# A change to a kernel

A Trainium2 kernel in raw Bass. Each change is traced through the code before it is run; then its result is given, and at the end why.

## The inputs

From the reference program:

~~~python
D_MODEL = 2048
BATCH = 1
SEQ = 256
DEPTH = 1
RET_HEADS = 4
RET_HEAD_DIM = 256
RET_WIDTH = RET_HEADS * RET_HEAD_DIM
RET_CHUNK = 128
RET_ROPE_THETA = 10000.0
MOBA_HEADS = 8
MOBA_HEAD_DIM = 128
MOBA_WIDTH = MOBA_HEADS * MOBA_HEAD_DIM
MOBA_BLOCK = 256
MOBA_TOPK = 3
MOBA_Q_CHUNK = 64
ROPE_THETA = 500000.0
ROT_DIM = MOBA_HEAD_DIM // 4
D_FF = 5632
CONV_WIDTH = 3
EPS = 1e-6
IN_SIZES = (RET_WIDTH, RET_WIDTH, RET_WIDTH, RET_WIDTH,
            MOBA_WIDTH, MOBA_WIDTH, MOBA_WIDTH,
            D_MODEL, D_MODEL)
IN_TOTAL = sum(IN_SIZES)
BRANCH_WIDTH = 1024
N_BRANCH = 3
A_HEADS = 8
A_KV_HEADS = 2
A_HEAD_DIM = 128
A_WIDTH = A_HEADS * A_HEAD_DIM
IDX_HEADS = 16
IDX_DIM = 64
TOPK_MAX = 256
IDX_SCALE = (IDX_DIM ** -0.5) * (IDX_HEADS ** -0.5)
A_SCALE = A_HEAD_DIM ** -0.5
B_HEADS = 8
B_Q_RANK = 512
B_KV_RANK = 256
B_NOPE = 128
B_ROPE = 64
B_QK_DIM = B_NOPE + B_ROPE
B_V = 128
B_WIDTH = B_HEADS * B_V
B_SCALE = B_QK_DIM ** -0.5
ROPE_THETA_2 = 10000.0
def setup_inputs(seed=0):
    out = dict(first_inputs(seed))
    for name, value in second_inputs(seed + 1).items():
        if name != "x":
            out[name + "_2"] = value
    return out
def setup_inputs(seed=0):
    import zlib
    import numpy as np
    out = dict(_drawn_inputs(seed))
    spreads = {}
    factors = {'ret_norm_w': 3.061,
     'conv_b': 6.304,
     'norm_g_2': 5.932,
     'mem_norm_g_2': 8.0,
     'a_q_norm_g_2': 8.0,
     'a_k_norm_g_2': 8.0,
     'b_q_lat_norm_g_2': 8.0,
     'b_kv_lat_norm_g_2': 8.0,
     'b_q_norm_g_2': 8.0,
     'b_k_norm_g_2': 8.0,
     'c_q_norm_g_2': 8.0,
     'c_k_norm_g_2': 8.0}
    for name, (base, spread) in spreads.items():
        noise = np.random.default_rng([zlib.crc32(name.encode()), seed]).standard_normal(out[name].shape)
        drawn = base * np.exp(spread * noise) if base else spread * noise
        out[name] = __import__('jax').numpy.asarray(drawn.astype(out[name].dtype))
    for name, factor in factors.items():
        out[name] = (out[name] * factor).astype(out[name].dtype)
    return out
~~~

## The kernel

This version passes the check below. Parts that the changes do not touch are left out, as marked.

~~~python
from contextlib import ExitStack
import concourse.bass as bass
import numpy as np
from concourse import mybir
F32 = mybir.dt.float32
F32R = mybir.dt.float32r
I32 = mybir.dt.int32
ALU = mybir.AluOpType
ACT = mybir.ActivationFunctionType
AX_X = mybir.AxisListType.X
ds = bass.ds
P = 128
D = 2048
S = 256
T = S // P
# ... lines 16 to 24 left out
W = 1024
# ... lines 26 to 31 left out
CAUS = 3 * P
# ... lines 33 to 49 left out
MOBA0, RET0, C0, A0, B0, HEADS = 0, 8, 12, 16, 24, 32
# ... lines 51 to 61 left out
NCON = _columns(CON, ("ident", P), ("eps", 32), ("half", 32), ("mask", CAUS), ("rcos", S), ("rsin", S),
                ("mcos", 64), ("msin", 64), ("freq", 32), ("lo", 1), ("hi", 1), ("hpi", 1))
def make_constants():
    c = np.zeros((P, NCON + 4 * CAUS), np.float32)
# ... lines 66 to 72 left out
    decay = np.zeros((P, 4, CAUS))
# ... lines 74 to 87 left out
    put("mcos", np.cos(a).reshape(P, -1))
    put("msin", np.sin(a).reshape(P, -1))
# ... lines 90 to 102 left out
class At:
    def __init__(self, base, i=0, per=0):
        self.base, self.i, self.per = base, i, per
    def count(self, k=0):
        return self.base + k + self.i * self.per if self.per else self.base + k
    def slot(self, k):
        return (self.base + k) % RING
    def turn(self, k):
        n = (self.base + k) // RING
        return n + self.i * (self.per // RING) if self.per else n
class Chain:
    def __init__(self, wait, sem):
        self.wait, self.sem, self.total, self.k, self.i, self.per = wait, sem, 0, 0, 0, 0
    def link(self, ins):
        self.k += 1
        ins.then_inc(self.sem, 1)
        self.wait(self.sem, self.total + self.k + self.i * self.per if self.per else self.total + self.k)
    def enter(self, i, per):
        self.total, self.k, self.i, self.per = self.total + self.k, 0, i, per
    def leave(self, n):
        assert self.k == self.per, (self.k, self.per)
        self.total, self.k, self.i, self.per = self.total + n * self.per, 0, 0, 0
def build(nc, x_in, mem_in, w_stream, params, final_w, pos_pack, constants, out):
    with ExitStack() as ctx:
        def sem(name):
            return ctx.enter_context(nc.semaphore(name))
# ... lines 129 to 134 left out
        def sb(name, shape, dt, at):
            return nc.alloc_sbuf_tensor_at(name, shape, dt, offset=at)
        KB = 1024
        at_x, at_ht, at_pa, at_pb, at_u2 = take(16 * KB), take(32 * KB), take(36 * KB), take(16 * KB), take(16 * KB)
        at_u0, at_u1 = take(16 * KB), take(16 * KB)
# ... lines 140 to 142 left out
        PAC = sb("PAC", [P, 8, T, CH], F32, at_pa)
        PB = sb("PB", [P, T, D], F32, at_pb)
        ROWS = sb("ROWS", [P, T, D], F32, at_pa)
        MEMR = sb("MEMR", [P, T, D], F32, at_pa + 16 * KB)
        MEMT = sb("MEMT", [P, KT, 2, S], F32R, at_pb)
        MQKV = sb("MQKV", [P, T, 3 * W], F32, at_pb)
        MERGED = {"merged1": sb("MERGED1", [P, T, D], F32, at_pb), "merged2": sb("MERGED2", [P, T, D], F32, at_pa + 20 * KB)}
        at_sgx = take(16 * KB)
# ... lines 151 to 153 left out
        U = [sb("U0", [P, 8, 2, S], F32R, at_u0), sb("U1", [P, 8, 2, S], F32R, at_u1),
             sb("U2", [P, 8, 2, S], F32R, at_u2)]
        ACTT = sb("ACTT", [P, FT, 2, S], F32R, at_u0)
        FINALW = sb("FINALW", [P, D], F32, at_u0 + 8 * KB)
        FU = sb("FU", [P, FT, S + 2], F32, at_u1)
        FC = sb("FC", [P, FT, S], F32, at_u1 + 4160)
        FY = sb("FY", [P, 2, S], F32, at_u1 + 4160 + 4 * KB)
        FA = sb("FA", [P, FT, S], F32, at_pa + 16 * KB)
        FP = sb("FP", [P, FT, S], F32, at_pa + 20 * KB)
        DECAY = sb("DECAY", [P, 4, CAUS], F32, at_u2 + 8 * KB)
        CKV = sb("CKV", [P, T, 2 * W], F32, at_sgx)
        JUNK = sb("JUNK", [P, T, D], F32, at_u1)
        BIAS = sb("BIAS", [P, REL_HEADS, CAUS], F32, at_u2)
        LATT = sb("LATT", [P, 6, 2, S], F32R, at_sgx + 4 * KB)
        SG = {"merge_moba": sb("SG_MOBA", [P, T, CH], F32, at_u2), "merge_c": sb("SG_C", [P, T, CH], F32, at_u2 + 12 * KB),
              "merge_a": sb("SG_A", [P, T, CH], F32, at_pa + 12 * KB)}
        TMP = sb("TMP", [P, T, CH], F32, at_pa + 16 * KB)
        SQQ = sb("SQQ", [P, T, 1536], F32, at_x)
        SQK = sb("SQK", [P, T, 8, P], F32, at_pa + 12 * KB)
        QK = sb("QK", [P, 2, T, 256], F32, at_x)
        QKT = sb("QKT", [P, 2, 2, S], F32, at_x + 4 * KB)
        SC = sb("SC", [P, 512], F32, at_x + 8 * KB)
# ... lines 176 to 181 stand in the diff
        DI = sb("DI", [P, 8, P], I32, at_x)
        OH = sb("OH", [P, 2, 8, P], F32R, at_x + 4 * KB)
        BE = sb("BE", [32, 8, P], F32, at_x + 12 * KB)
        RAW = sb("RAW", [P, RING, GK, CH], F32, take(16 * KB))
        WH = sb("WH", [P, RING, GK, CH], F32R, take(16 * KB))
        WL = sb("WL", [P, RING, GK, CH], F32R, take(16 * KB))
        CONST = sb("CONST", [P, NCON], F32, take(4 * NCON // 32 * 32 + 32))
        PARAM = sb("PARAM", [P, NPAR], F32, take(4 * NPAR // 32 * 32 + 32))
        POSI = sb("POSI", [P, 2], I32, take(32))
        ROPE = sb("ROPE", [P, 2, 2, T, 32], F32, take(1024))
        JK = sb("JK", [P, 256], F32, take(1024))
# ... lines 193 to 198 left out
        RS = sb("RS", [P, 2], F32, take(32))
        RI = sb("RI", [P, 2], F32, take(32))
        M8 = sb("M8", [P, T, 8], F32, take(64))
        assert cursor[0] <= nc.sbuf_usable_end
        PS = ctx.enter_context(nc.psum_tensor("PS", [P, 8, 512], F32))
        bias_scratch = nc.dram_tensor("bias_scratch", (32, 3, 32, P), F32, kind="Internal").ap()
        x_scratch = nc.dram_tensor("x_scratch", (S, D), F32, kind="Internal").ap()
        def con(name, rows=P):
            o, n = CON[name]
            return CONST[0:rows, o:o + n]
        def par(name, k=0, n=1):
            o = k + PAR[name][0]
            return PARAM[:, ds(o, n)]
        def gate_chunk(col):
            return SGX[:, ds(col * T, T * CH)].rearrange("p (t n) -> p t n", t=T)
        ident = con("ident")
        IK, IW, KV_LAT, KPE = slice(0, 64), 64, slice(80, 336), slice(336, 400)
        PB_KV, PB_Z, PB_KPE = slice(512, 768), 768, slice(768 + W, 768 + W + 64)
# ... lines 217 to 245 left out
        tr_hi = sem("tr_hi")
        tr_lo = sem("tr_lo")
        qk_raw = sem("qk_raw")
        qk_ms = sem("qk_ms")
        qk_fixed = sem("qk_fixed")
        qk_tr = sem("qk_tr")
        qkt_ready = sem("qkt_ready")
# ... lines 253 to 258 stand in the diff
        o_ms = sem("o_ms")
        o_rstd = sem("o_rstd")
        o_rows = sem("o_rows")
        ot_done = sem("ot_done")
        ot_hi = sem("ot_hi")
        head_out = sem("head_out")
        gate_ready = sem("gate_ready")
        merged_ready = sem("merged_ready")
# ... lines 267 to 305 left out
        MOBA = dict(d=[128], causal=True, dv=128, scale=128 ** -0.5, u=1)
# ... lines 307 to 322 left out
        def _(sp):
# ... lines 324 to 326 left out
            for g in range(RING):
                cols = slice(g * CH, (g + 1) * CH)
                sp.dma_start(X[:, :, cols], rows(x_in)[:, :, cols]).then_inc(x_first[g], 16)
                load(g, ds(g, 1), g)
            with sp.Fori(1, GROUPS // RING) as r:
                for s in range(RING):
                    sp.wait_ge(lo_split, r * RING + (s + 1 - RING))
                    load(None, ds(r * RING + s, 1), s)
            for g in range(GROUPS // RING * RING, GROUPS):
                sp.wait_ge(lo_split, g + 1 - RING)
                load(g, ds(g, 1), g % RING)
        @block.gpsimd
        def _(pool):
            def hold(sem, value):
                pool.wait_ge(sem, value)
                pool.sem_inc(pool_held, 1)
            ch = Chain(hold, pool_chain)
            link = ch.link
            def rstd(n, ready, done_sem, value, ms=MS):
                hold(ready, value)
                link(pool.tensor_tensor(ms[:, 0:n], ms[:, 0:n], con("eps")[:, 0:n], ALU.add))
                ins = pool.tensor_tensor(ms[:, 0:n], ms[:, 0:n], con("half")[:, 0:n], ALU.pow)
                if done_sem is None:
# ... lines 350 to 352 left out
            def rotate(x1, x2, cos, sin, t1, t2, last_sem):
                link(pool.tensor_tensor(t1, x2, sin, ALU.mult))
                link(pool.tensor_tensor(t2, x1, sin, ALU.mult))
                link(pool.tensor_tensor(x1, x1, cos, ALU.mult))
                link(pool.tensor_tensor(x2, x2, cos, ALU.mult))
                link(pool.tensor_tensor(x1, x1, t1, ALU.subtract))
                pool.tensor_tensor(x2, x2, t2, ALU.add).then_inc(last_sem, 1)
            hold(con_loaded, 16)
# ... lines 361 to 376 stand in the diff
            tmp = JK[:, 0:256].rearrange("p (t d) -> p t d", t=T)
            with pool.Fori(0, 4) as h:
                ch.enter(h, 2 * 5 + 1 + 1)
                H = At(RET0, h, 1)
                hold(qk_tr, H.count(1))
                for a in range(2):
                    x1 = PA[:, :, ds(h * 256 + a * W, P)]
                    x2 = PA[:, :, ds(h * 256 + (a * W + P), P)]
                    y1, y2 = QK[:, a, :, 0:P], QK[:, a, :, P:256]
                    link(pool.tensor_tensor(y1, x1, cos, ALU.mult))
                    link(pool.tensor_tensor(tmp, x2, sin, ALU.mult))
                    link(pool.tensor_tensor(y1, y1, tmp, ALU.subtract))
                    link(pool.tensor_tensor(y2, x2, cos, ALU.mult))
                    link(pool.tensor_tensor(tmp, x1, sin, ALU.mult))
                    ins = pool.tensor_tensor(y2, y2, tmp, ALU.add)
                    if a:
                        ins.then_inc(qk_fixed, 1)
                    else:
                        link(ins)
                hold(o_ms, At(0, h, 1).count(1))
                link(pool.tensor_tensor(MS[:, 0:2], MS[:, 0:2], con("eps")[:, 0:2], ALU.add))
                pool.tensor_tensor(MS[:, 0:2], MS[:, 0:2], con("half")[:, 0:2], ALU.pow).then_inc(o_rstd, 1)
            ch.leave(4)
            hold(head_out, RET0 + 4 + 1)
            hold(pos_loaded, 32)
            with pool.Fori(0, NCH) as i:
                for seg in range(3):
                    hold(dist_used, At(seg + 1, i, 3).count())
                    q = POSB[:, ds(i * 8 + (32 if seg else 0), 8)].unsqueeze(2).broadcast_to([P, 8, P])
# ... lines 406 to 411 left out
            hold(x_stored, 16 * NCH)
            hold(prod_free, 2 + PROD0["a_proj"])
            with pool.Fori(0, 4) as h:
                ch.enter(h, 3)
                hold(qk_tr, At(C0, h, 1).count(1))
                link(pool.tensor_copy(QK[:, 0], PB[:, :, ds(h * 256, 256)]))
                pool.tensor_copy(QK[:, 1], CKV[:, :, ds(h * 256, 256)]).then_inc(qk_raw, 1)
                rstd(4, qk_ms, None, At(0, h, 1).count(1))
                f = QK[:].rearrange("p a t d -> p (a t) d")
                pool.tensor_tensor(f, f, MS[:, 0:4].unsqueeze(2).broadcast_to([P, 4, 256]), ALU.mult).then_inc(qk_fixed, 1)
            ch.leave(4)
            hold(prod_free, 2 + PROD0["b_proj"])
            hold(head_out, C0 + 4 + 1)
            link(pool.tensor_copy(QK[:, 1, :, 0:64], PAC[:, 7, :, IK]))
            pool.tensor_copy(QK[:, 1, :, 64:P], PAC[:, 7, :, IK]).then_inc(idx_fixed, 1)
            with pool.Fori(0, 2) as i:
                for p in range(4):
                    hold(idx_tr, At(1 + p, i, 4).count())
                    src = PAC[:, ds(i + 5, 1), :, p * P:(p + 1) * P].rearrange("p a t d -> p (a t) d")
                    pool.tensor_copy(QK[:, 0, :, 0:P], src).then_inc(idx_fixed, 1)
            def inverse_roots(ms):
                eps, half = [con(n)[:, 0:ms.shape[1] * ms.shape[2]].rearrange("p (t h) -> p t h", t=ms.shape[1])
# ... lines 434 to 436 left out
            hold(lat_ms, 1)
            link(pool.tensor_tensor(MS[:, 0:4], MS[:, 0:4], con("eps")[:, 0:4], ALU.add))
            pool.tensor_tensor(MS[:, 0:4], MS[:, 0:4], con("half")[:, 0:4], ALU.pow).then_inc(lat_rstd, 1)
            hold(a_ms, 1)
            inverse_roots(MST[:, 0])
            inverse_roots(MST[:, 1, :, 0:2])
            hold(sel_ready, 2)
            with pool.Fori(0, 2) as kv:
                for r in range(4):
                    hold(qk_tr, At(A0 + r, kv, 4).count(1))
                    q = PAC[:, ds(kv, 1), :, r * P:(r + 1) * P].rearrange("p a t d -> p (a t) d")
                    if r == 0:
                        pool.tensor_tensor(QK[:, 1, :, 0:P], PAC[:, 2, :, ds(kv * P, P)],
                                           MST[:, 1, :, ds(kv, 1)].broadcast_to([P, T, P]), ALU.mult)
                    pool.tensor_tensor(QK[:, 0, :, 0:P], q, MST[:, 0, :, ds(kv * 4 + r, 1)].broadcast_to([P, T, P]),
                                       ALU.mult).then_inc(qk_fixed, 1)
            hold(bq_ms, 1)
            hold(rope_ready, 1)
            inverse_roots(MST[:, 0])
            hold(bk_ms, 1)
            link(pool.tensor_tensor(MST[:, 1], MST[:, 1], MS[:, 4:6].unsqueeze(2).broadcast_to([P, T, 8]), ALU.add))
            inverse_roots(MST[:, 1])
            with pool.Fori(0, 8) as h:
                ch.enter(h, 1 + 1 + 5)
                hold(qk_tr, At(B0, h, 1).count(1))
                q_rms, k_rms = MST[:, 0, :, ds(h, 1)], MST[:, 1, :, ds(h, 1)]
                pool.tensor_tensor(QK[:, 0, :, 0:192], QB[:, :, ds(h * 192, 192)], q_rms.broadcast_to([P, T, 192]), ALU.mult)
                pool.tensor_tensor(QK[:, 1, :, 0:P], KVB[:, :, ds(h * 256, P)], k_rms.broadcast_to([P, T, P]), ALU.mult)
                link(pool.tensor_tensor(QK[:, 1, :, P:192], PB[:, :, PB_KPE], k_rms.broadcast_to([P, T, 64]), ALU.mult))
                f = QK[:, :, :, P:192]
                gains = par("brope", 0, 128).rearrange("p (a d) -> p a d", a=2).unsqueeze(2).broadcast_to([P, 2, T, 64])
                link(pool.tensor_tensor(f, f, gains, ALU.mult))
                t = JK[:, 0:256].rearrange("p (z a t d) -> p z a t d", z=2, a=2, t=T)
                rotate(QK[:, :, :, P:P + 32], QK[:, :, :, P + 32:P + 64], ROPE[:, 0], ROPE[:, 1], t[:, 0], t[:, 1], qk_fixed)
            ch.leave(8)
        @block.tensor
        def _(pe):
# ... lines 474 to 504 left out
            def product_loop(name, iters, parts, steps=None, first=0):
                with pe.Fori(first, iters) as i:
# ... lines 507 to 526 left out
            def head_transpose(br, H, parts):
                pe.wait_ge(qk_fixed, H.count(1))
                pe.wait_ge(head_out, H.count(1))
                for a in range(parts):
                    for c, n in enumerate(br["d"]):
                        for t in range(T):
                            ins = pe.transpose(PS[0:n, 4 + a, c * S + t * P:c * S + (t + 1) * P],
                                               QK[:, a, t, c * P:c * P + n], ident)
                ins.then_inc(qk_tr, 1)
            def head_scores(br, H):
                pe.wait_ge(qkt_ready, H.count(1))
                last = len(br["d"]) - 1
                if br is RET:
                    for s, cols in enumerate((slice(0, S), slice(S, CAUS))):
                        for c in range(2):
                            ins = pe.matmul(PS[:, 6, cols], QKT[:, 1, c, s * P:(s + 1) * P], QKT[:, 0, c, s * P:S],
                                            start=c == 0, stop=c == last)
                    ins.then_inc(scores, 1)
                    pe.sem_inc(pt_done, 1)
                    return
                col = 0
                for t in range(T):
                    keys = (t + 1) * P if br["causal"] else S
                    for c, n in enumerate(br["d"]):
                        ins = pe.matmul(PS[:, 6, col:col + keys], QKT[0:n, 0, c, t * P:(t + 1) * P],
                                        QKT[0:n, 1, c, 0:keys], start=c == 0, stop=c == last)
                    col += keys
                ins.then_inc(scores, 1)
            def head_probs(br, H):
                pe.wait_ge(probs, H.count(1))
# ... lines 557 to 562 stand in the diff
                blocks = ([[0], [1, 2]] if br["causal"] else [[0, 1], [2, 3]])
                for t in range(T):
                    for s, b in enumerate(blocks[t]):
                        ins = pe.matmul(PS[:, 4, t * dv:(t + 1) * dv], PT[:, b * P:(b + 1) * P], v(s),
                                        start=s == 0, stop=s == len(blocks[t]) - 1)
                ins.then_inc(pv_done, 1)
            def head_output(br, H):
                pe.wait_ge(o_rows, H.count(1))
                for c in range(br["dv"] // P):
                    for t in range(T):
                        ins = pe.transpose(PS[:, 5, c * S + t * P:c * S + (t + 1) * P], OF[:, t, c * P:(c + 1) * P], ident)
                ins.then_inc(ot_done, 1)
            def head_steps(br, H, v, at=(0, 1, 3, 4, 6), parts=2):
                return dict(zip(at, (lambda: head_transpose(br, H, parts), lambda: head_scores(br, H), lambda: head_probs(br, H),
                                     lambda: head_values(br, H, v), lambda: head_output(br, H))))
            pe.sem_inc(qk_tr, 1)
            pe.sem_inc(idx_tr, 1)
            pe.sem_inc(bias_done, 2)
# ... lines 581 to 601 left out
            warm_up(9)
            pe.wait_ge(con_loaded, 16)
            first_group()
            arriving = as_it_arrives("h1", X)
            for q in range(1, GD):
                arriving(q)
                rows_product(At(0), 0, q, q, GD, HT)
            product(At(0), At(1), GD, GD, HT)
# ... lines 610 to 619 stand in the diff
                if p in st:
                    st[p]()
            product_loop("merge_moba", NCH, [(GD, HT), (GW, U[1])], ret_step)
            def bias_step(i, p):
                if p not in BIAS_AT:
                    return
                k = At(BIAS_AT.index(p), i, len(BIAS_AT))
                pe.wait_ge(onehot, k.count(1))
# ... lines 628 to 667 left out
            def ffn_up(g, u, j, before=None, products_before=None):
# ... lines 669 to 672 left out
                for q in range(GD):
                    if before:
                        before(q)
                    def body(slot):
                        late = q == 0 and products_before is not None
# ... lines 678 to 716 left out
            with pe.Fori(0, FB - 1) as b:
# ... lines 718 to 732 left out
            def c_step(i, p):
                st = head_steps(CMEM, At(C0, i, 1), lambda s: CKV[:, s, ds(i * 256 + W, 256)], (4, 6, 9, 11, 14))
# ... lines 735 to 763 left out
            def a_step(i, p):
                r = p // 6
                st = head_steps(ASP, At(A0 + r, i, 4), lambda s: PAC[:, 2, s, ds(i * P + 256, P)], (0, 1, 3, 4, 5),
# ... lines 767 to 777 left out
            def b_step(i, p):
                r = p // 6
                h = i * 2 + r
                st = head_steps(BLA, At(B0 + r, i, 2), lambda s: KVB[:, s, ds(h * 256 + P, P)], (0, 1, 3, 4, 5))
# ... lines 782 to 808 left out
        def _(act):
            ch = Chain(act.wait_ge, act_chain)
            link = ch.link
            def split(g, j):
# ... lines 813 to 815 left out
                act.activation(WH[:, g.slot(j)], RAW[:, g.slot(j)], ACT.Copy).then_inc(hi_split, 1)
            def evacuate(n, end, dst):
                act.wait_ge(group_used, end)
                pair = 2 * (n.base % 2)
                act.activation(dst, PS[:, pair:pair + 2, :], ACT.Copy).then_inc(prod_free, 1)
            def evacuations(name, g, i, p, per_iter, dst, func=ACT.Copy, x_scale=False):
                if p % GD == GD - 1:
# ... lines 823 to 826 left out
                    o = dst(i * (per_iter * CH) + c * CH if n.per else c * CH)
# ... lines 828 to 835 left out
            def project(name, iters, dst, steps=None, links=0, first=0, func=ACT.Copy):
                with act.Fori(first, iters) as i:
                    ch.enter(i, links)
                    g = At(GROUP0[name], i, 2 * GD)
                    for p in range(2 * GD):
                        split(g, p + RING)
                        evacuations(name, g, i, p, 2, dst, func, name in ("moba_proj", "ret_proj", "gates_ret"))
                        if steps:
                            steps(i, p)
                ch.leave(iters - first)
            def mean_squares(pairs, scale, done, junk=None):
                for n, (src, acc) in enumerate(pairs):
                    o = junk if junk is not None else PS[:, 4:8, :].rearrange("p b n -> p (b n)")
# ... lines 849 to 852 left out
            def transposed(name, dst, ks, gain):
                for k in ks:
                    at = TR[name] + k
                    act.wait_ge(tr_done, at + 1)
                    act.activation(dst[:, k, 0, :], PS[:, 4 + at % 4, 0:S], ACT.Copy,
                                   scale=par(gain, k) if gain else 1.0).then_inc(tr_hi, 1)
            def head_transpose(br, H, gains, parts=2):
                act.wait_ge(qk_tr, H.count(2))
                for a in range(parts):
                    whole = len(set(br["d"])) == 1 and not gains
                    for c, n in enumerate([P] if whole else br["d"]):
                        w = S * len(br["d"]) if whole else S
                        dst = QKT[:, a].rearrange("p c s -> p (c s)")[0:n, c * S:c * S + w]
                        ins = act.activation(dst, PS[0:n, 4 + a, c * S:c * S + w], ACT.Copy,
                                             scale=par(gains[a], c) if gains and c < PAR[gains[a]][1] else 1.0)
                ins.then_inc(qkt_ready, 1)
            def head_exp(br, H, M):
                act.wait_ge(maxima, M.count(1))
                cut = P if br["causal"] else S
                end = CAUS if br["causal"] else 2 * S
                act.activation(PR[:, 0:cut], SC[:, 0:cut], ACT.Exp, bias=NM[:, 0:1], accum_out=RS[:, 0:1])
                act.activation(PR[:, cut:end], SC[:, cut:end], ACT.Exp, bias=NM[:, 1:2], accum_out=RS[:, 1:2]).then_inc(probs, 1)
            def head_probs(br, H):
                act.wait_ge(pt_done, H.count(1))
                n = CAUS if br["causal"] else 512
                act.activation(PT[:, 0:n], PS[:, 7, 0:n], ACT.Copy).then_inc(pt_ready, 1)
# ... lines 879 to 887 stand in the diff
                act.wait_ge(qk_raw, N.count(1))
                d = sum(br["d"])
                mean_squares([(QK[:, a, t, 0:d], MS[:, 2 * a + t:2 * a + t + 1]) for a in range(2) for t in range(T)],
                             float(d) ** -0.5, qk_ms, JK[:, 0:d])
            def head_steps(br, H, M, h, gains=None, at=(0, 1, 3, 6), parts=2):
                return dict(zip(at, (lambda: head_transpose(br, H, gains, parts), lambda: head_exp(br, H, M),
                                     lambda: head_probs(br, H), lambda: head_output(br, H, h))))
            act.dma_start(CONST[:, 0:NFIRST], constants[:, 0:NFIRST]).then_inc(con_loaded, 16)
            act.dma_start(PARAM[:, 0:KT], params[:, 0:KT]).then_inc(attn_loaded, 16)
            act.sem_inc(prod_free, 2)
            act.wait_ge(warm_ready, 1)
            act.activation(JK[:, 0:2], JK[:, 0:2], ACT.Copy)
            act.sem_inc(bias_copied, 1)
            act.sem_inc(bias_stored, 16)
            act.sem_inc(idx_relu, 1)
# ... lines 903 to 909 left out
            for p in range(2 * GD):
# ... lines 911 to 925 left out
                if p in (GD + 3, 2 * GD - 1):
# ... lines 927 to 929 left out
                    scaled_by_x(MQKV[:, :, c * CH:(c + 1) * CH], 2 * c, ACT.Copy).then_inc(prod_free, 1)
            act.wait_ge(par_loaded, 16)
            act.activation(REL[:, 0, :], par("rel", 0, 32), ACT.Copy).then_inc(rel_hi, 1)
            act.wait_ge(ang_ready, 1)
            act.wait_ge(tables_loaded, 16)
            for a in range(2):
                act.activation(ROPE[:, 1, a], ANG[:, 0], ACT.Sin)
                ins = act.activation(ROPE[:, 0, a], ANG[:, 1], ACT.Sin, scale=-1.0, bias=con("hpi"))
            ins.then_inc(rope_ready, 1)
# ... lines 939 to 945 stand in the diff
            act.wait_ge(prod_free, 2 + PROD0["merge_moba"])
            act.activation(PA[:, :, 3 * W:4 * W], PA[:, :, 3 * W:4 * W], ACT.Silu).then_inc(gate_ready, 1)
            def merge(name, iters, chunks, links=0, steps=None):
                per = chunks * (GD + GW)
                with act.Fori(0, iters) as i:
                    ch.enter(i, links)
                    g = At(GROUP0[name], i, per)
                    for p in range(per):
# ... lines 954 to 966 left out
                ch.leave(iters)
            def ret_step(i, p):
                H = At(RET0, i, 1)
                if p == 4:
                    head_transpose(RET, H, None)
                elif p == 7:
                    act.wait_ge(pv_done, H.count(1))
                    mean_squares([(PS[:, 4, t * 256:(t + 1) * 256], MS[:, t:t + 1]) for t in range(T)], 1 / 16.0, o_ms, JK[:])
                elif p == 10:
                    head_output(RET, H, i)
# ... lines 977 to 979 left out
            def bias_step(i, p):
# ... lines 981 to 986 left out
                act.activation(BE[:].rearrange("p (b q) s -> p b (q s)", b=2), PS[0:32, 4:6, :], ACT.Copy).then_inc(bias_copied, 1)
                act.wait_ge(bias_copied, k.count(2))
                act.dma_start(bias_scratch[:, s % 3, ds(i * 16 + s // 3 * 8, 8), :], BE[:]).then_inc(bias_stored, 16)
# ... lines 990 to 1031 left out
            def up_copy(u, end, f, tile):
# ... lines 1033 to 1035 left out
                act.activation(FC[:, f, :], PS[:, 4 * (u.base % 2) + f, 0:S], ACT.Copy).then_inc(ffn_copied, 1)
# ... lines 1037 to 1039 left out
            def block_hi(blk, end):
                act.wait_ge(ffn_prod, blk.count(1))
                if end is not None:
                    act.wait_ge(group_used, end)
                act.activation(ACTT[:, :, 0, :], FP[:], ACT.Copy).then_inc(ffn_hi, 1)
# ... lines 1045 to 1056 left out
            with act.Fori(0, FB - 1) as b:
# ... lines 1058 to 1097 left out
            act.activation(PB[:, :, W:2 * W], PB[:, :, W:2 * W], ACT.Silu).then_inc(gate_ready, 1)
# ... lines 1099 to 1104 left out
            with act.Fori(0, 4) as i:
                ch.enter(i, 3)
                g = At(GROUP0["a_proj"], i, 2 * GD)
                for p in range(2 * GD):
                    split(g, p + RING)
                    if p % GD == GD - 1:
                        c = p // GD
                        dst = PAC[:, ds(i * 2 + c, 1)].rearrange("p a t n -> p (a t) n")
# ... lines 1113 to 1122 left out
            def index_step(p):
                if p % 2 and p // 2 < PAIRS:
# ... lines 1125 to 1127 left out
                    act.activation(QKT[:, 0, 0, :], PS[:, 4, 0:S], ACT.Copy).then_inc(idx_ready, 1)
                elif p % 2 == 0 and 0 < p // 2 <= PAIRS:
# ... lines 1130 to 1133 left out
                    act.activation(PR[:, 0:CAUS], PS[:, 7, 0:CAUS], ACT.Relu).then_inc(idx_relu, 1)
# ... lines 1135 to 1155 left out
            act.sem_inc(a_ms, 1)
# ... lines 1157 to 1162 left out
            def latent_steps(p):
                if p == 2:
                    act.activation(PB[:, :, PB_Z:PB_Z + W], PB[:, :, PB_Z:PB_Z + W], ACT.Silu).then_inc(gate_ready, 1)
# ... lines 1166 to 1201 left out
            def b_step(i, p):
                r = p // 6
                st = head_steps(BLA, At(B0 + r, i, 2), At(20 + r, i, 2), i * 2 + r, ("bqn", "bkn"), (0, 1, 3, 5))
# ... lines 1205 to 1228 left out
        def _(dve):
            ch = Chain(dve.wait_ge, dve_chain)
            link = ch.link
# ... lines 1232 to 1235 left out
            def stream(name, iters, per, steps=None, first=0):
                with dve.Fori(first, iters) as i:
# ... lines 1238 to 1241 left out
            def scaled_rows(dst, src, t, gain=None, cols=slice(0, D), inv=MS):
                if gain is None:
                    return dve.tensor_scalar(dst[:, t, cols], src[:, t, cols], inv[:, t:t + 1], None, ALU.mult)
                return dve.scalar_tensor_tensor(out=dst[:, t, cols], in0=src[:, t, cols], scalar=MS[:, t:t + 1],
                                                in1=gain, op0=ALU.mult, op1=ALU.mult)
# ... lines 1247 to 1252 left out
            def transposed(name, dst, ks, gain):
                for k in ks:
                    at = TR[name] + k
                    dve.wait_ge(tr_hi, at + 1)
                    hi, ps = dst[:, k, 0, :].bitcast(F32), PS[:, 4 + at % 4, 0:S]
                    if gain:
                        ins = dve.scalar_tensor_tensor(out=dst[:, k, 1, :], in0=ps, scalar=par(gain, k), in1=hi,
                                                       op0=ALU.mult, op1=ALU.subtract)
                    else:
                        ins = dve.tensor_tensor(dst[:, k, 1, :], ps, hi, ALU.subtract)
                    ins.then_inc(tr_lo, 1)
            def head_scores(br, H, M, h):
                dve.wait_ge(scores, H.count(1))
                if br is RET:
                    dve.tensor_tensor(PT[:, 0:CAUS], PS[:, 6, 0:CAUS], DECAY[:, ds(h, 1), :].rearrange("p a n -> p (a n)"),
                                      ALU.mult).then_inc(pt_ready, 1)
                    dve.sem_inc(probs, 1)
                    return
                if br["causal"]:
                    mask = BIAS[:, ds(h, 1), :].rearrange("p a n -> p (a n)") if br is ASP else con("mask")
                    link(dve.scalar_tensor_tensor(out=SC[:, 0:CAUS], in0=PS[:, 6, 0:CAUS], scalar=br["scale"], in1=mask,
                                                  op0=ALU.mult, op1=ALU.add))
                    cut, end = P, CAUS
                else:
                    link(dve.tensor_scalar(SC[:], PS[:, 6, :], br["scale"], None, ALU.mult))
                    cut, end = S, 2 * S
                dve.tensor_reduce(NM[:, 0:1], SC[:, 0:cut], AX_X, ALU.max, negate=True)
                dve.tensor_reduce(NM[:, 1:2], SC[:, cut:end], AX_X, ALU.max, negate=True).then_inc(maxima, 1)
            def head_values(br, H, gate):
                dv = br["dv"]
                if br is RET:
                    dve.wait_ge(o_rstd, At(H.base - RET0, H.i, H.per).count(1))
                    inv = MS
                else:
                    dve.wait_ge(probs, H.count(1))
                    link(dve.reciprocal(RI[:], RS[:]))
                    inv = RI
                dve.wait_ge(pv_done, H.count(1))
                for t in range(T):
                    o, ps = OF[:, t, 0:dv], PS[:, 4, t * dv:(t + 1) * dv]
                    if gate is None:
                        ins = dve.tensor_scalar(o, ps, inv[:, t:t + 1], None, ALU.mult)
                    else:
# ... lines 1296 to 1308 stand in the diff
                    else:
                        ins = dve.tensor_tensor(lo, ps, hi, ALU.subtract)
                ins.then_inc(head_out, 1)
            def head_steps(br, H, M, h, gate=None, at=(1, 4, 6)):
                return dict(zip(at, (lambda: head_scores(br, H, M, h), lambda: head_values(br, H, gate),
                                     lambda: head_output(br, H, h))))
            dve.memset(JK[:, 0:2], 0.0)
            dve.memset(U[1][:, 0, :, :].bitcast(F32), 0.0).then_inc(warm_ready, 1)
            for s, n in ((head_out, 1), (dist_used, 1), (idx_sum, 1), (ffn_free, 2)):
                dve.sem_inc(s, n)
# ... lines 1319 to 1332 left out
            posf = RI
            link(dve.tensor_copy(posf[:], POSI[:]))
            for t in range(T):
                link(dve.tensor_scalar(ANG[:, 0, t], con("freq"), posf[:, t:t + 1], None, ALU.mult))
# ... lines 1337 to 1339 left out
            turns = JK[:, 0:T * 32]
            link(dve.tensor_scalar(turns_i, ang, float(1 / (2 * np.pi)), None, ALU.mult))
            link(dve.tensor_copy(turns, turns_i))
            for part in (6.28125, 0.0019340515136718750, 1.2556659146770e-06):
                link(dve.scalar_tensor_tensor(out=ang, in0=turns, scalar=-part, in1=ang, op0=ALU.mult, op1=ALU.add))
            link(dve.tensor_scalar(ang, ang, 3.1415925, -3.1415925, ALU.min, ALU.max))
            dve.scalar_tensor_tensor(out=mag, in0=ang, scalar=-1.0, in1=ang, op0=ALU.mult, op1=ALU.max).then_inc(ang_ready, 1)
            stream("moba_proj", 3, 2 * GD, first=1)
            with dve.Fori(0, 4) as i:
                ch.enter(i, 4)
# ... lines 1350 to 1358 stand in the diff
            def merge(name, iters, chunks, merged, links=0, steps=None):
                add = name == "merge_a"
                per = chunks * (GD + GW)
                with dve.Fori(0, iters) as i:
                    ch.enter(i, links)
                    g = At(GROUP0[name], i, per)
                    for p in range(per):
                        split(g, p + RING)
# ... lines 1367 to 1369 left out
                        if r == GD + GW - 1:
# ... lines 1371 to 1373 left out
                            ps = PS[:, 2 * (n.base % 2):2 * (n.base % 2) + 2, :]
                            m = merged[:, :, ds(i * (chunks * CH) + b * CH, CH)]
                            dve.tensor_tensor(TMP[:] if add else m, ps, SG[name][:], ALU.mult).then_inc(prod_free, 1)
# ... lines 1377 to 1379 left out
                ch.leave(iters)
            def ret_step(i, p):
                st = head_steps(RET, At(RET0, i, 1), None, i, lambda t: PA[:, t, ds(i * 256 + 3 * W, 256)], (5, 8, 10))
# ... lines 1383 to 1385 left out
            def bias_step(i, p):
# ... lines 1387 to 1392 left out
                link(dve.tensor_scalar(hot, DI[:], con("lo"), None, ALU.is_ge))
                dve.scalar_tensor_tensor(out=hot, in0=DI[:], scalar=con("hi"), in1=hot.bitcast(F32), op0=ALU.is_lt,
                                         op1=ALU.mult).then_inc(onehot, 1)
                dve.wait_ge(onehot, k.count(1))
                dve.sem_inc(dist_used, 1)
            with dve.Fori(0, 2) as i:
                ch.enter(i, len(BIAS_AT))
# ... lines 1400 to 1402 left out
            ch.leave(2)
            def up_chunk(name, merged, c):
# ... lines 1405 to 1407 left out
                ps = PS[:, 2 * (n % 2):2 * (n % 2) + 2, :]
                gated = gate_chunk(c * CH)
                dve.tensor_tensor(gated, ps, gated, ALU.mult).then_inc(prod_free, 1)
# ... lines 1411 to 1448 left out
            def up_sums(u, tile):
# ... lines 1450 to 1453 left out
                dve.sem_inc(ffn_free, 1)
            def conv(f, tile, feature, silu_done):
                z, y = FU[:, f, :], FY[:, f % 2, :]
                if silu_done is not None:
                    dve.wait_ge(ffn_silu, silu_done)
                link(dve.tensor_scalar(y, z[:, 2:S + 2], par("conv", feature * 4 + 2), par("conv", feature * 4 + 3),
                                       ALU.mult, ALU.add))
                link(dve.scalar_tensor_tensor(out=y, in0=z[:, 1:S + 1], scalar=par("conv", feature * 4 + 1), in1=y,
                                              op0=ALU.mult, op1=ALU.add))
                dve.scalar_tensor_tensor(out=y, in0=z[:, 0:S], scalar=par("conv", feature * 4), in1=y,
                                         op0=ALU.mult, op1=ALU.add).then_inc(ffn_conv, 1)
            def b_tile(f, tile, feature, silu_done):
                conv(f, tile, feature, silu_done)
                dve.wait_ge(ffn_conv, tile.count(1))
                ins = dve.tensor_tensor(FP[:, f, :], FA[:, f, :], FY[:, f % 2, :], ALU.mult)
# ... lines 1469 to 1523 left out
            dve.sem_inc(x_done, 1)
# ... lines 1525 to 1561 left out
            for p in range(3 * GD):
                split(At(GROUP0["b_proj"]), p + RING)
                if p % 2 and 3 <= p < TOPK_AT:
# ... lines 1565 to 1572 left out
                    dve.sem_inc(idx_sum, 1)
# ... lines 1574 to 1634 left out
            for p in range(NCH * GD):
# ... lines 1636 to 1645 left out
                elif p % GD == GD - 1:
                    link(residual("out2", p))
                    dve.sem_inc(prod_free, 1)
                    dve.sem_inc(out_ready, 1)
# ... lines 1650 to 1745 left out
~~~

## The check

Each version is built for the chip and then run in the instruction-level simulator with its race detector on. The run must end, and the outputs must be finite and agree with the reference within bounds. A version can fail by a data race, a semaphore race, a deadlock, NaN or inf, wrong values, a read of memory that it has not written, or a refusal by the build. The simulator fills memory that was never written with NaN and refuses most reads of bytes that still belong to an earlier tile.

## Change 1, to the kernel above

~~~diff
--- before.py
+++ after.py
@@ -176,6 +176,7 @@
         PR = sb("PR", [P, 512], F32, at_x + 10 * KB)
         PT = sb("PT", [P, 512], F32, at_x + 12 * KB)
         OF = sb("OF", [P, T, 256], F32, at_x + 14 * KB)
+        VH = sb("VH", [P, 2, T, P], F32, at_u2)
         POSB = sb("POSB", [P, POSN], I32, at_u2 + 4 * KB)
         ANG = sb("ANG", [P, 2, T, 32], F32, at_u1)
         ANGI = sb("ANGI", [P, T * 32], I32, at_u1 + KB)
@@ -253,6 +254,7 @@
         scores = sem("scores")
         maxima = sem("maxima")
         probs = sem("probs")
+        probs_scaled = sem("probs_scaled")
         pt_done = sem("pt_done")
         pt_ready = sem("pt_ready")
         pv_done = sem("pv_done")
@@ -361,16 +363,18 @@
             rstd(2, norm_ms, norm_rstd, 1, XR)
             hold(tables_loaded, 16)
             hold(prod_free, 2 + 6)
-            with pool.Fori(0, 8) as h:
-                ch.enter(h, 7)
-                H = At(MOBA0, h, 1)
-                hold(qk_tr, H.count(1))
-                link(pool.tensor_copy(QK[:, 0, :, 0:P], MQKV[:, :, ds(h * P, P)]))
-                link(pool.tensor_copy(QK[:, 1, :, 0:P], MQKV[:, :, ds(h * P + W, P)]))
-                v = JK[:, 0:128].rearrange("p (z a t d) -> p z a t d", z=2, a=2, t=T)
-                tab = [con(n).rearrange("p (a t d) -> p a t d", a=2, t=T) for n in ("mcos", "msin")]
-                rotate(QK[:, :, :, 0:16], QK[:, :, :, 16:32], tab[0], tab[1], v[:, 0], v[:, 1], qk_fixed)
-            ch.leave(8)
+            with pool.Fori(0, 4) as i:
+                ch.enter(i, 2 * 8)
+                for r in range(2):
+                    h = i * 2 + r
+                    hold(qk_tr, At(MOBA0 + r, i, 2).count(1))
+                    link(pool.tensor_copy(QK[:, 0, :, 0:P], MQKV[:, :, ds(h * P, P)]))
+                    link(pool.tensor_copy(QK[:, 1, :, 0:P], MQKV[:, :, ds(h * P + W, P)]))
+                    link(pool.tensor_copy(VH[:, r], MQKV[:, :, ds(h * P + 2 * W, P)]))
+                    v = JK[:, 0:128].rearrange("p (z a t d) -> p z a t d", z=2, a=2, t=T)
+                    tab = [con(n).rearrange("p (a t d) -> p a t d", a=2, t=T) for n in ("mcos", "msin")]
+                    rotate(QK[:, :, :, 0:16], QK[:, :, :, 16:32], tab[0], tab[1], v[:, 0], v[:, 1], qk_fixed)
+            ch.leave(4)
             hold(prod_free, 2 + 6 + 4)
             cos = con("rcos").rearrange("p (t d) -> p t d", t=T)
             sin = con("rsin").rearrange("p (t d) -> p t d", t=T)
@@ -557,6 +561,15 @@
                 for b in range(3 if br["causal"] else 4):
                     ins = pe.transpose(PS[:, 7, b * P:(b + 1) * P], PR[:, b * P:(b + 1) * P], ident)
                 ins.then_inc(pt_done, 1)
+            def moba_probs(H, M):
+                pe.wait_ge(probs_scaled, M.count(1))
+                head_probs(MOBA, H)
+            def moba_output(H, r):
+                pe.wait_ge(pt_ready, H.count(1))
+                pe.matmul(PS[:, 4, 0:S], VH[:, r, 0], PT[:, 0:S], start=True, stop=False)
+                ins = pe.matmul(PS[:, 4, P:S], VH[:, r, 1], PT[:, S:CAUS], start=False, stop=True)
+                ins.then_inc(ot_done, 1)
+                pe.sem_inc(pv_done, 1)
             def head_values(br, H, v):
                 pe.wait_ge(pt_ready, H.count(1))
                 dv = br["dv"]
@@ -610,10 +623,15 @@
             product_loop("moba_proj", 3, [(GD, HT)] * 2, first=1)
             def moba_step(i, p):
                 for r in range(2):
-                    h = i * 2 + r
-                    st = head_steps(MOBA, At(MOBA0 + r, i, 2), lambda s: MQKV[:, s, ds(h * P + 2 * W, P)], (2, 3, 5, 6, 7))
-                    if p - 8 * r in st:
-                        st[p - 8 * r]()
+                    H = At(MOBA0 + r, i, 2)
+                    if p - 8 * r == 2:
+                        head_transpose(MOBA, H, 2)
+                    elif p - 8 * r == 3:
+                        head_scores(MOBA, H)
+                    elif p - 8 * r == 5:
+                        moba_probs(H, At(r, i, 2))
+                    elif p - 8 * r == 6:
+                        moba_output(H, r)
             product_loop("ret_proj", 4, [(GD, HT)] * 2, moba_step)
             def ret_step(i, p):
                 st = head_steps(RET, At(RET0, i, 1), lambda s: PA[:, s, ds(i * 256 + 2 * W, 256)], (4, 5, None, 7, 10))
@@ -879,9 +897,10 @@
             def head_output(br, H, h):
                 act.wait_ge(ot_done, H.count(1))
                 nd = br["dv"] // P
+                bank = 4 if br is MOBA else 5
                 for c in range(nd):
                     dst = U[br["u"]][:, ds(h * nd + c, 1), 0, :]
-                    ins = act.activation(dst, PS[:, 5:6, c * S:(c + 1) * S], ACT.Copy,
+                    ins = act.activation(dst, PS[:, bank:bank + 1, c * S:(c + 1) * S], ACT.Copy,
                                          scale=par("ret", h * nd + c) if br is RET else 1.0)
                 ins.then_inc(ot_hi, 1)
             def head_squares(br, N):
@@ -939,7 +958,7 @@
             project("moba_proj", 3, lambda c: MQKV[:, :, ds(c, CH)], first=1)
             def moba_step(i, p):
                 for r in range(2):
-                    st = head_steps(MOBA, At(MOBA0 + r, i, 2), At(r, i, 2), i * 2 + r, None, (2, 3, 5, 7))
+                    st = head_steps(MOBA, At(MOBA0 + r, i, 2), At(r, i, 2), i * 2 + r, None, (2, 3, 5, 6))
                     if p - 8 * r in st:
                         st[p - 8 * r]()
             project("ret_proj", 4, lambda c: PA[:, :, ds(c, CH)], moba_step)
@@ -1296,13 +1315,20 @@
                         ins = dve.scalar_tensor_tensor(out=o, in0=ps, scalar=inv[:, t:t + 1], in1=gate(t),
                                                        op0=ALU.mult, op1=ALU.mult)
                 ins.then_inc(o_rows, 1)
+            def moba_scale(H):
+                dve.wait_ge(probs, H.count(1))
+                link(dve.reciprocal(RI[:], RS[:]))
+                dve.tensor_scalar(PR[:, 0:P], PR[:, 0:P], RI[:, 0:1], None, ALU.mult)
+                dve.tensor_scalar(PR[:, P:CAUS], PR[:, P:CAUS], RI[:, 1:2], None, ALU.mult).then_inc(probs_scaled, 1)
+                dve.sem_inc(o_rows, 1)
             def head_output(br, H, h):
                 dve.wait_ge(ot_hi, H.count(1))
                 nd = br["dv"] // P
+                bank = 4 if br is MOBA else 5
                 for c in range(nd):
                     u = U[br["u"]]
                     hi, lo = u[:, ds(h * nd + c, 1), 0, :].bitcast(F32), u[:, ds(h * nd + c, 1), 1, :]
-                    ps = PS[:, 5:6, c * S:(c + 1) * S]
+                    ps = PS[:, bank:bank + 1, c * S:(c + 1) * S]
                     if br is RET:
                         ins = dve.scalar_tensor_tensor(out=lo, in0=ps, scalar=par("ret", h * nd + c), in1=hi,
                                                        op0=ALU.mult, op1=ALU.subtract)
@@ -1350,9 +1376,13 @@
                 for p in range(2 * GD):
                     split(At(GROUP0["ret_proj"], i, 2 * GD), p + RING)
                     for r in range(2):
-                        st = head_steps(MOBA, At(MOBA0 + r, i, 2), At(r, i, 2), i * 2 + r, None, (3, 6, 7))
-                        if p - 8 * r in st:
-                            st[p - 8 * r]()
+                        H = At(MOBA0 + r, i, 2)
+                        if p - 8 * r == 3:
+                            head_scores(MOBA, H, At(r, i, 2), i * 2 + r)
+                        elif p - 8 * r == 4:
+                            moba_scale(H)
+                        elif p - 8 * r == 6:
+                            head_output(MOBA, H, i * 2 + r)
             ch.leave(4)
             dve.wait_ge(gate_ready, 1)
             dve.wait_ge(decay_loaded, 16)
~~~

### Trace

1. Hunks in order.
- SBUF: adds `VH`, [P, 2, T, P] F32, at `at_u2`. That is 2·2·128·4 = 2048 bytes and takes no new space.
- Semaphores: adds `probs_scaled`.
- Pool: the MoBA loop goes from 8 trips to 4 trips of 2 heads. It gains a copy of V into `VH[:, r]`, and the chain length per trip becomes 16.
- PE: adds `moba_probs` and `moba_output` (bank 4, `ot_done`, `pv_done`). `moba_step` now runs at steps 2, 3, 5, 6.
- ACT: `head_output` picks bank 4 for MOBA, and its step moves from 7 to 6.
- DVE: adds `moba_scale` (RI, PR, `probs_scaled`, `o_rows`). `head_output` uses bank 4, with steps at 3, 4, 6.

2. Pool chain. Each head links three copies and five operations in `rotate`, which is 8, so two heads give 16. `ch.enter(i, 2 * 8)` matches, and the assert in `leave` holds. After `leave(4)` the total grows by 64 (formerly 56), and later loops build on `total`, so they follow. The wait `hold(qk_tr, At(MOBA0 + r, i, 2).count(1))` gives 1, 2 for i=0; 5, 6 for i=2; and 7, 8 for i=3. These equal h+1, as before. `pool_held` gets more increments. No printed line waits on it.

3. The V copy. The source `MQKV[:, :, ds(h * P + 2 * W, P)]` is [P, 2, 128]. At h=7 the columns are 2944 to 3071 of 3072, and `VH[:, r]` has the same shape. Could V be unwritten at the first copy? Pool first does `hold(prod_free, 2 + 6)`. Two of those counts are seeds, and six are the 512-column chunks that make 3072. All chunks are therefore evacuated.

4. Is `VH` complete when PE reads it? The copy is linked, so Pool waits for its completion before `rotate`. The last op of `rotate` increments `qk_fixed`, and PE waits for that in `head_transpose` before `moba_output` of the same head. The cross-core caution for consecutive Pool instructions is met by the chain wait.

5. Can slot r be overwritten too early? Head 2 (slot 0) is written after `qk_tr` >= 3, meaning the transposes of head 1 completed. On PE these sit at p=10 of trip 0, while head 0's output is at p=6. The Trainium skill's TensorE page says matmuls complete in program order, so head 0's reads are over. Head 7 waits for 8, which is head 6's transpose, after head 5's output. Two slots suffice at every trip.

6. What else lives in the first 2 KiB of `at_u2`? `SG_MOBA`, `BIAS` and U2 start there; `POSB` starts at 4 KiB and `DECAY` at 8 KiB, so both are clear. `SG_MOBA` belongs to `merge_moba`, whose products PE issues after `ret_proj`, so after head 7's output. A gate evacuation in the printed style waits on `group_used` of a later PE group. The exact merge write is among lines left out. The names `BIAS` and U2 belong to later branches. No printed early writer touches these bytes.

7. Normalisation on DVE. `moba_scale` waits `probs` for H, then links the reciprocal, so RI is visible to the next two ops. `PR[:, 0:P]` holds the queries of t=0 and `PR[:, P:CAUS]` those of t=1. Partitions are queries, so columns 0 and 1 of RI are the right scalars. Shapes are 128 and 256 columns in SBUF, a legal in-place `tensor_scalar`. The increment is on the second op; the engine is strict FIFO, so the first write precedes it, and the two ops touch disjoint columns. There is no dependent read between them on DVE.

8. PR across engines. PE waits `probs_scaled` at `At(r, i, 2).count(1)`: 1, 2 in trip 0, 5 and 6 in trip 2, and 8 at the end, one per head. The next head's Exp on ACT waits `maxima`, which DVE raises after `moba_scale` and after `scores` of that head. Those scores follow PE's transposes of PR. RS and NM are protected by the same order.

9. The matmul. PT block 0 is keys 0 × queries 0-127, block 1 is keys 0 × queries 128-255, and block 2 is keys 1 × queries 128-255. `VH[:, r, 0]` as lhsT is [keys 0, d], and with `PT[:, 0:S]` it gives [d, 256]. The second matmul adds `VH[:, r, 1]` with `PT[:, S:CAUS]`, 128 columns, into `P:S`. The first has start and sets the bits of columns 0-255, so the second accumulates onto 128-255. Queries 0-127 need only keys 0. The result has the same layout as the old bank 5 transpose, [d, q]. Both operands are F32, in SBUF, and the output stays within one bank.

10. Bank 4 reuse. The q transpose also sits in bank 4. ACT reads it and increments `qkt_ready`, and PE waits for that in `head_scores` before the output matmul. ACT then reads bank 4 after `ot_done`, and DVE after `ot_hi`. The next head's transpose waits `head_out`, count h+1 including the seed, so both readers are finished. The first RET head also uses `head_transpose` with that wait. No two engines meet in bank 4.

11. PT reuse. ACT writes PT for the next head after that head's `pt_done`, later on PE than `moba_output`. For RET, DVE writes PT after `scores` 9, also later on PE. Both orders hold.

12. Replaced counters. The old path raised `pv_done`, `o_rows` and `ot_done` once a head. The new one raises `pv_done` by `pe.sem_inc`, `o_rows` by `dve.sem_inc`, and `ot_done` on the matmul, eight each. RET's first waits are 9 on each, which need RET's own increments. Is the early firing of a sequencer increment harmful? No remaining MoBA wait uses `pv_done` or `o_rows`; the data order goes through `ot_done`, attached to the second matmul.

13. DVE chain: `ch.enter(i, 4)`. Each head has one link in `head_scores` and one in `moba_scale`; two heads make 4.

14. Deadlock, first head. At p=3 DVE makes the maxima and ACT the Exp. At p=4 ACT splits group 8, DVE splits it and scales. At p=5 PE transposes after the scale, and ACT copies PT. At p=6 PE multiplies, ACT copies, DVE subtracts. ACT's split at p=6 needs slots freed by group 6. Group 6 was split at p=2, and PE's step 6 needs only ACT's step 5. PE's step 5 needs DVE's p=4, which needs ACT's split of p=4, ahead of ACT's p=5. The second head is the same shifted by 8, ending at 14 < 16. No cycle appears whether the PE step stands before or after its group. Wrapping into the next trip, the transpose at p=2 needs head_out from p=14 and `qk_fixed`, for which Pool waits on the transpose at p=10.

15. `MQKV` lifetime. Its last V reader is now Pool rather than PE. `MERGED1` overwrites these bytes from DVE in `merge_moba`, after PE groups that follow `qk_fixed` 8, itself after the linked copy. Covered.

16. Weighing: no fault found. The riskiest new access is the two-slot `VH` on bytes shared with `SG_MOBA`. Reuse of a slot is closed by `hold(qk_tr, At(MOBA0 + r, i, 2).count(1))`. What remains uncertain is the left-out merge lines. The forecast is that the version passes.

Verdict before the run: it passes the check (chance of passing: 90 in 100).

### Result

The version read memory that it had not written, or went out of bounds.

~~~text
RuntimeError: Attempt to read data for sbuf tensor MQKV_57 (id: 14) accessed memory that's potentially conflicting with
  - VH_90 (line 136, 
~~~

## Trying a fix

The cut message names a read of MQKV (id 14) on bytes held by VH; line 136 is the return in sb. MQKV takes 2·3072·4 bytes, or 24 KB, from at_pb, whose own region is 16 KB. Its last 8 KB fill the start of at_u2. At t=1 that first 2 KB holds columns 1024 to 1535: the keys of heads 0 to 3. Head 0's copy into VH[:, 0] overwrites columns 1024 to 1279, and head 1's key copy then reads 1152 to 1279. The added VH declaration set this off. VH needs 2048 bytes that stay free of MQKV through all eight heads. DECAY occupies 8 to 14 KB of at_u2, so exactly 2 KB remain above it; moving only the base keeps both slots and the waits on them.

~~~diff
--- before.py
+++ after.py
@@ -177,5 +177,5 @@
         PT = sb("PT", [P, 512], F32, at_x + 12 * KB)
         OF = sb("OF", [P, T, 256], F32, at_x + 14 * KB)
-        VH = sb("VH", [P, 2, T, P], F32, at_u2)
+        VH = sb("VH", [P, 2, T, P], F32, at_u2 + 14 * KB)
         POSB = sb("POSB", [P, POSN], I32, at_u2 + 4 * KB)
         ANG = sb("ANG", [P, 2, T, 32], F32, at_u1)
~~~

MQKV ends at 8 KB of at_u2 and DECAY at 14 KB, so VH fills 14 to 16 KB and ends with the region. MEMT, U2 and SG_C also cover those bytes, but their printed uses belong to other phases. No count or wait changes. The risks are a left-out early user of the same bytes, or a fault in the new matmul path, which the stopped run never reached; neither shows in the printed lines. Chance of passing: 87 in 100.

The patched version passed the check.

The run confirms the address repair: the check passes with the order and counts of the change kept, though the patched version was not run on a chip. The patch cures the fault and gives up nothing. The forecast says of `MEMT`, `U2` and `SG_C` that "their printed uses belong to other phases", yet `MEMT` is printed only in its declaration, `SG_C` is reached only through `SG[name][:]` in `merge`, whose call for `merge_c` is left out, and which branches use U2 is not printed either; that part guessed at left-out lines.

## Why change 1 failed

The deciding rule is that a tensor placed by offset owns the bytes that its shape gives, whatever `take` reserved. Before the change no Pool line in the MoBA loop wrote into `MQKV`; it was only read there, so its tail in `at_u2` stayed whole.

The refusal of another tensor's bytes is the check's rule. By the code's addresses a chip would also be harmed: heads 1 to 3 would score their queries against V data in place of their second 128 keys (t=1), finite but wrong (not run).

The trace in hindsight. Step 6 went wrong. It asked "What else lives in the first 2 KiB of `at_u2`?" and answered with `SG_MOBA`, `BIAS` and U2, the names whose base is `at_u2`. It assumed that a buffer stays inside the region whose base it names, and concluded "No printed early writer touches these bytes." The line `at_x, at_ht, at_pa, at_pb, at_u2 = take(16 * KB), take(32 * KB), take(36 * KB), take(16 * KB), take(16 * KB)` was there to test that. The body of `take` is left out; that `at_u2` follows `at_pb` is read from this line and borne out by the message.

Step 3 found the width of 3072 columns but never turned two rows of it into bytes. Step 15 treated the lifetime of `MQKV` only against the later `MERGED1`. The order it gives for the V reads holds, but "Covered" left out the writes to `VH` inside the same Pool loop. Its "overwrites these bytes" is also true only of V at t=0: `MERGED1` ends after 16 KB, and V at t=1 lies at 4 to 8 KB of `at_u2`, where `POSB` starts. Step 16 weighed `VH` only against `SG_MOBA` and put the remaining doubt in the merge lines. Step 5 checked slot reuse only among `VH` users; its order holds, and the patched version rests on it.

To carry over. When a change places a new buffer at a fixed offset, compute the byte interval of every buffer live then, including those based in the preceding region, since one may run past its own `take`.
